# A change to a kernel

A Trainium2 kernel in Tile for eight cores. Each change is traced through the code before it is run; then its result is given, and at the end why.

## The inputs

From the reference program:

~~~python
D_MODEL = 1024
BATCH = 1
SEQ = 512
DEPTH = 1
N_META = 16
BLOCK = 128
N_PAD = BLOCK - N_META
EPS = 1e-6
N_BRANCH = 4
SB_DIM = 64
SB_HEADS = D_MODEL // 128
SB_W = SB_HEADS * SB_DIM
RET_QK = 64
RET_V = 128
RET_HEADS = D_MODEL // 256
RET_QK_W = RET_HEADS * RET_QK
RET_V_W = RET_HEADS * RET_V
RW_DIM = 64
RW_HEADS = D_MODEL // 128
RW_W = RW_HEADS * RW_DIM
RW_W_LORA = 64
RW_A_LORA = 64
RW_V_LORA = 32
RW_G_LORA = 128
RW_IN = 3 * RW_W + RW_W_LORA + RW_A_LORA + RW_G_LORA
RW_LN_EPS = 64e-5
SW_DIM = 64
SW_QH = D_MODEL // 128
SW_KVH = SW_QH // 4
SW_G = SW_QH // SW_KVH
SW_Q_W = SW_QH * SW_DIM
SW_KV_W = SW_KVH * SW_DIM
WINDOW = 128
D_FF = 4 * D_MODEL
IN_SIZES = (SB_W, SB_W, SB_W,
            RET_QK_W, RET_QK_W, RET_V_W, RET_V_W,
            RW_IN,
            SW_Q_W, SW_KV_W, SW_KV_W,
            N_BRANCH * D_MODEL)
N_IN = 3 * SB_W + 2 * RET_QK_W + 2 * RET_V_W + RW_IN + SW_Q_W + 2 * SW_KV_W + N_BRANCH * D_MODEL
~~~

The reference program's inputs, by name, type and shape, before any split over the cores:

~~~text
x: bfloat16 [1, 512, 1024]
meta: bfloat16 [16, 1024]
norm1_g: bfloat16 [1, 1024]
w_in: bfloat16 [1, 1024, 9728]
rw_mu: bfloat16 [1, 1792]
rw_w0: bfloat16 [1, 512]
rw_w2: bfloat16 [1, 64, 512]
rw_a0: bfloat16 [1, 512]
rw_a2: bfloat16 [1, 64, 512]
rw_g2: bfloat16 [1, 128, 512]
rw_kk: bfloat16 [1, 512]
rw_ka: bfloat16 [1, 512]
rw_rk: bfloat16 [1, 8, 64]
rw_ln_g: bfloat16 [1, 512]
rw_ln_b: bfloat16 [1, 512]
rw_v0: bfloat16 [0, 512]
rw_v1: bfloat16 [0, 1024, 32]
rw_v2: bfloat16 [0, 32, 512]
sw_qn_g: bfloat16 [1, 64]
sw_kn_g: bfloat16 [1, 64]
sw_sink: bfloat16 [1, 8]
p_sb: bfloat16 [1, 512, 1024]
p_ret: bfloat16 [1, 512, 1024]
p_rw: bfloat16 [1, 512, 1024]
p_sw: bfloat16 [1, 512, 1024]
w_o: bfloat16 [1, 1024, 1024]
norm2_g: bfloat16 [1, 1024]
w_up: bfloat16 [1, 1024, 4096]
w_down: bfloat16 [1, 4096, 1024]
~~~

## The kernel

This version passes the check below. Parts that the changes do not touch are left out, as marked.

~~~python
import numpy as np
import ml_dtypes
import concourse.bass as bass
import concourse.tile as tile
from concourse import mybir
BF = mybir.dt.bfloat16
F32 = mybir.dt.float32
U16 = mybir.dt.uint16
A = mybir.AluOpType
AF = mybir.ActivationFunctionType
AX = mybir.AxisListType
ALL8 = ("core_a", "core_b", "hbm")
GROUPS = [list(range(8))]
C0 = -0.5 * float(np.exp(-0.5))
NEG = -1.0e30
def input_shard_spec():
    last = (None, None, ALL8)
    vec = (None, ALL8)
    return {
        "rw_w0": vec, "rw_a0": vec, "rw_kk": vec, "rw_ka": vec, "rw_ln_g": vec, "rw_ln_b": vec,
        "rw_w2": last, "rw_a2": last, "rw_g2": last, "rw_rk": (None, ALL8, None),
        "sw_sink": vec, "norm2_g": vec,
        "p_sb": last, "p_ret": last, "p_rw": last, "p_sw": last, "w_o": last,
        "w_up": last, "w_down": (None, ALL8, None),
    }
def _tables():
    bf = ml_dtypes.bfloat16
    s = np.arange(128)[:, None]
    t = np.arange(128)[None, :]
    ident = np.eye(128, dtype=np.float32)
    strict = (s < t).astype(np.float32)
    incl = (s <= t).astype(np.float32)
    cb = np.concatenate([ident, -strict, incl, strict, incl], axis=1).astype(bf)
    lev = []
    for l in range(7):
        b = 1 << l
        same = (s // (2 * b)) == (t // (2 * b))
        lev.append((same & (s % (2 * b) < b) & (t % (2 * b) >= b)))
    cm = np.zeros((128, 7, 2, 64), np.uint16)
    for l in range(7):
        b = 1 << l
        hi = (np.arange(128) // b) % 2 == 1
        cm[:, l, 0] = lev[l].T[:, ~hi]
        cm[:, l, 1] = lev[l][:, hi]
    cm = cm.reshape(128, -1)
    bias = np.full((8, 128, 384), NEG, np.float32)
    p = np.arange(128)[:, None]
    j = np.arange(128)[None, :]
    for h in range(8):
        sl = 2.0 ** (-8.0 * (h + 1) / 8)
        bias[h, :, 0:128] = np.where(p - j >= 0, -sl * (p - j), NEG)
        bias[h, :, 240:256] = 0.0
        bias[h, :, 256:384] = np.where(p + 128 - j < 128, -sl * (p + 128 - j), NEG)
    dec = np.zeros((8, 2, 528), np.float64)
    i = np.arange(528) - 264
    for c in range(8):
        g = np.log(1.0 - 2.0 ** (-5.0 - (c // 2)))
        dec[c, 0] = np.exp(g * i)
        dec[c, 1] = np.exp(-g * i) * 0.125
    return cb, cm, ident, bias, dec.astype(np.float32)
def build(tc, ins, outs, dbg=None):
# ... lines 62 to 64 left out
    d_cm = nc.inline_tensor(cm_np, name="t_cm")
# ... lines 66 to 68 left out
    pid = nc.sync.partition_id()
    pida = nc.scalar.partition_id()
    with tc.sbuf_pool(name="sb", bufs=1) as P, tc.psum_pool(name="ps", bufs=1) as PP:
        def sb(shape, dt, name, tag=None, bufs=1):
            return P.tile(shape, dt, name=name, tag=tag or name, bufs=bufs)
        cnt = [0]
        def big():
            cnt[0] += 1
            return PP.tile([128, 1024], F32, name=f"pb{cnt[0]}", tag="big", bufs=2)
        def bank(dt=F32, shape=None):
            cnt[0] += 1
            return PP.tile(shape or ([128, 512] if dt == F32 else [128, 1024]), dt, name=f"pk{cnt[0]}", tag="bank", bufs=4)
        dma = nc.sync.dma_start
        X = sb([128, 4, 1024], BF, "X")
        XM = sb([128, 1024], BF, "XM")
        nc.vector.memset(XM[:], 0.0)
        xr = ins["x"][0].rearrange("(b p) d -> p b d", p=128)
        dma(X[:, 0], xr[:, 0])
        dma(X[:, 1], xr[:, 1])
        g1b = sb([128, 1024], BF, "g1b")
        nc.scalar.dma_start(g1b[:], ins["norm1_g"][0].partition_broadcast(128))
        dma(X[:, 2], xr[:, 2])
        dma(X[:, 3], xr[:, 3])
        dma(XM[112:128, :], ins["meta"][:, :])
        CB = sb([128, 640], BF, "CB")
        nc.scalar.dma_start(CB[:], d_cb[:, :])
        ident = CB[:, 0:128]
        mask4 = CB[:, 128:640]
        wi = ins["w_in"][0].rearrange("(k p) n -> p k n", p=128)
        WZ = sb([128, 8, 640], BF, "WZ")
        WT = sb([128, 8, 512], BF, "WT")
        WG = sb([128, 8, 4, 128], BF, "WG")
        WV2 = sb([128, 8, 64], BF, "WV2")
        def wseg(dst, off):
            dma(dst, wi[:, :, bass.ds(off, dst.shape[-1])])
        wseg(WZ[:, :, 0:64], pid * 64 + 3072)
        wseg(WZ[:, :, 64:128], pid * 64 + 3584)
        dma(WZ[:, :, 128:384], wi[:, :, 4608:4864])
        wseg(WT[:, :, 448:512], pid * 64 + 4096)
        PV = sb([128, 16], BF, "PV")
        PF = sb([128, 16], F32, "PF")
        nc.vector.memset(PV[:], 0.0)
        sd = nc.scalar.dma_start
        def pcol(c, lo, hi, src):
            sd(PV[lo:hi, c:c + 1], src.unsqueeze(1))
        mu = ins["rw_mu"][0]
        pcol(0, 0, 64, mu[bass.ds(pida * 64, 64)])
        pcol(0, 64, 128, mu[bass.ds(pida * 64 + 512, 64)])
        pcol(1, 0, 128, mu[1536:1664])
        pcol(2, 0, 128, mu[1664:1792])
        pcol(3, 0, 64, ins["rw_w0"][0])
        pcol(4, 0, 64, ins["rw_a0"][0])
        pcol(5, 0, 64, ins["rw_kk"][0])
        pcol(6, 0, 64, ins["rw_ka"][0])
        pcol(7, 0, 64, ins["rw_rk"][0, 0])
        pcol(8, 0, 128, ins["norm2_g"][0])
        BR = sb([128, 6, 64], BF, "BR")
        sd(BR[:, 0], mu[bass.ds(pida * 64 + 1024, 64)].partition_broadcast(128))
        sd(BR[:, 1], ins["rw_ln_g"][0].partition_broadcast(128))
        sd(BR[:, 2], ins["rw_ln_b"][0].partition_broadcast(128))
        sd(BR[:, 3], ins["sw_qn_g"][0].partition_broadcast(128))
        sd(BR[:, 4], ins["sw_kn_g"][0].partition_broadcast(128))
        sd(BR[:, 5, 0:1], ins["sw_sink"][0].partition_broadcast(128))
        WA2 = sb([128, 64], BF, "WA2")
        sd(WA2[0:64, :], ins["rw_w2"][0])
        sd(WA2[64:128, :], ins["rw_a2"][0])
        G2 = sb([128, 64], BF, "G2")
        sd(G2[:], ins["rw_g2"][0])
        wseg(WT[:, :, 0:64], pid * 64 + 1024)
        wseg(WT[:, :, 64:128], (pid // 4) * 64 + 5504)
        wseg(WT[:, :, 128:192], pid * 64 + 2048)
        wseg(WT[:, :, 192:256], (pid // 2) * 128 + (1 - pid % 2) * 64 + 2048)
        wseg(WT[:, :, 256:320], pid * 64 + 2560)
        wseg(WT[:, :, 320:384], pid * 64 + 4864)
        wseg(WT[:, :, 384:448], (pid // 4) * 64 + 5376)
        wseg(WZ[:, :, 512:576], pid * 64)
        wseg(WZ[:, :, 576:640], pid * 64 + 512)
        wseg(WZ[:, :, 384:448], (pid // 2) * 64 + 1536)
        wseg(WZ[:, :, 448:512], (pid // 2) * 64 + 1792)
        CM = sb([128, 7, 2, 64], U16, "CM")
        dma(CM[:], d_cm[:, :].rearrange("p (l a t) -> p l a t", l=7, a=2))
        DEC = sb([128, 528], F32, "DEC")
        for q in range(2):
            dma(DEC[64 * q:64 * q + 64, :], d_dec[bass.ds(pid, 1), q, :][0].partition_broadcast(64))
        SWB = sb([128, 384], F32, "SWB")
        dma(SWB[:], d_bias[bass.ds(pid, 1), :, :][0])
        IDF = sb([128, 128], F32, "IDF")
        dma(IDF[:], d_id[:, :])
        for b in range(4):
            wseg(WG[:, :, b], pid * 128 + 5632 + 1024 * b)
        PW = sb([128, 2, 8, 128], BF, "PW")
        for p0, j0, n in ((0, 0, "p_sb"), (64, 0, "p_ret"), (64, 1, "p_rw"), (0, 1, "p_sw")):
            dma(PW[p0:p0 + 64, j0], ins[n][0].rearrange("(r p) n -> p r n", p=64))
        WO = sb([128, 8, 128], BF, "WO")
        dma(WO[:], ins["w_o"][0].rearrange("(k p) n -> p k n", p=128))
        XO = sb([128, 4, 128], BF, "XO")
        dma(XO[:], xr[:, :, bass.ds(pid * 128, 128)])
        WU = sb([128, 8, 512], BF, "WU")
        dma(WU[:], ins["w_up"][0].rearrange("(k p) n -> p k n", p=128))
        WD = sb([128, 4, 1024], BF, "WD")
        dma(WD[:], ins["w_down"][0].rearrange("(k p) n -> p k n", p=128))
        nc.vector.tensor_copy(PF[:], PV[:])
        PM = sb([128, 8], F32, "PM")
        nc.vector.tensor_scalar(out=PM[:, 0:3], in0=PF[:, 0:3], scalar1=-1.0, scalar2=1.0, op0=A.mult, op1=A.add)
        nc.vector.tensor_scalar(out=PM[:, 3:5], in0=PF[:, 3:5], scalar1=0.5, scalar2=None, op0=A.mult)
        nc.vector.tensor_scalar(out=PM[:, 5:6], in0=PF[:, 6:7], scalar1=0.5, scalar2=None, op0=A.mult)
        nc.vector.tensor_scalar(out=PM[:, 6:7], in0=PF[:, 6:7], scalar1=-0.5, scalar2=1.0, op0=A.mult, op1=A.add)
        nc.vector.tensor_scalar(out=PM[:, 7:8], in0=PF[:, 8:9], scalar1=0.5, scalar2=None, op0=A.mult)
        mh = sb([128, 16], F32, "mh")
        nc.gpsimd.memset(mh[:], -0.5)
        onesf = sb([128, 528], F32, "onesf")
        nc.gpsimd.memset(onesf[:], 1.0)
        onesb = sb([64, 1], BF, "onesb")
        nc.gpsimd.memset(onesb[:], 1.0)
        sink32 = sb([128, 1], F32, "sink32")
        nc.vector.tensor_copy(sink32[:], BR[:, 5, 0:1])
        wv2f = sb([128, 64], BF, "wv2f")
        nc.vector.tensor_scalar(out=wv2f[:], in0=BR[:, 0], scalar1=-1.0, scalar2=1.0, op0=A.mult, op1=A.add)
        hT = sb([128, 8, 641], BF, "hT")
        nc.gpsimd.memset(hT[:, :, 0:113], 0.0)
        ssx = sb([128, 5], F32, "ssx")
        junk = sb([128, 1024], BF, "junk")
        rsx = sb([128, 5], F32, "rsx")
        for c in (1, 2, 3, 4, 0):
            src = XM[:] if c == 0 else X[:, c - 1]
            nc.scalar.activation(junk[:], src, AF.Square, accum_out=ssx[:, c:c + 1])
            nc.vector.tensor_scalar(out=ssx[:, c:c + 1], in0=ssx[:, c:c + 1], scalar1=1.0 / 1024, scalar2=1e-6, op0=A.mult, op1=A.add)
            nc.gpsimd.tensor_tensor(out=rsx[:, c:c + 1], in0=ssx[:, c:c + 1], in1=mh[:, 0:1], op=A.pow)
            H = sb([128, 1024], BF, f"H{c}", "H", 2)
            nc.vector.scalar_tensor_tensor(out=H[:], in0=src, scalar=rsx[:, c:c + 1], in1=g1b[:], op0=A.mult, op1=A.mult)
            pt = bank(BF)
            for k in range(8):
                nc.tensor.transpose(pt[:, k * 128:(k + 1) * 128], H[:, k * 128:(k + 1) * 128], ident)
            pv = pt[:].rearrange("p (k t) -> p k t", k=8)
            if c == 0:
                nc.vector.tensor_copy(hT[:, :, 113:129], pv[:, :, 112:128])
            elif c % 2:
                nc.scalar.copy(hT[:, :, 1 + 128 * c:129 + 128 * c], pv)
            else:
                nc.vector.tensor_copy(hT[:, :, 1 + 128 * c:129 + 128 * c], pv)
        def zt(col, w=128):
            ps = big()
            for k in range(8):
                nc.tensor.matmul(ps[0:w, 512:1024], WZ[:, k, col:col + w], hT[:, k, 129:641], start=(k == 0), stop=(k == 7))
            for k in range(8):
                nc.tensor.matmul(ps[0:w, 496:512], WZ[:, k, col:col + w], hT[:, k, 113:129], start=(k == 0), stop=(k == 7))
            return ps
        def shift_mix(ps, mcol, out):
            t = sb([128, 528], F32, f"smt{mcol}", "smt", 2)
            nc.scalar.activation(t[:], ps[:, 496:1024], AF.Identity, scale=PM[:, mcol:mcol + 1])
            nc.vector.scalar_tensor_tensor(out=out[:, 1:528], in0=ps[:, 496:1023], scalar=PF[:, mcol:mcol + 1], in1=t[:, 1:528], op0=A.mult, op1=A.add)
            nc.vector.tensor_copy(out[:, 0:1], t[:, 0:1])
        cwa = sb([128, 528], BF, "cwa")
        shift_mix(zt(128), 1, cwa)
        crk = sb([128, 528], BF, "crk")
        shift_mix(zt(0), 0, crk)
        ck = sb([64, 528], BF, "ck")
        nc.vector.tensor_copy(ck[:], crk[64:128, :])
        th = sb([64, 528], BF, "th")
        nc.scalar.activation(th[:], cwa[0:64, :], AF.Tanh)
        ts_ = sb([64, 528], F32, "ts")
        ps = big()
        nc.tensor.matmul(ps[0:64, 512:1024], WA2[0:64, :], th[:, 16:528], start=True, stop=True)
        nc.tensor.matmul(ps[0:64, 496:512], WA2[0:64, :], th[:, 0:16], start=True, stop=True)
        nc.scalar.activation(ts_[:], ps[0:64, 496:1024], AF.Tanh, bias=PM[0:64, 3:4], scale=0.5)
        ta = sb([64, 528], F32, "ta")
        ps = big()
# ... lines 236 to 241 left out
        D = sb([64, 5, 129], F32, "D")
# ... lines 243 to 245 left out
        E = sb([64, 5, 129], BF, "E")
# ... lines 247 to 251 left out
        KR = sb([64, 5, 2, 128], BF, "KR")
        BK = sb([64, 5, 2, 128], BF, "BK")
        sqk = sb([64, 640], BF, "sqk")
# ... lines 255 to 265 left out
        nc.vector.tensor_tensor(out=kp[:], in0=ck[:], in1=mk[:], op=A.mult)
        def parts(dst, j):
            return ((dst[:, 0:1, j, 112:128], slice(0, 16), 0), (dst[:, 1:5, j, :], slice(16, 528), 1))
        def tok(ap, sl):
            v = ap[:, sl]
            return v.unsqueeze(1) if sl.stop == 16 else v.rearrange("p (c t) -> p c t", c=4)
        def win(e, which, s):
            return (e[:, 0:1, 112 + s:128 + s] if which == 0 else e[:, 1:5, s:128 + s])
        for dst, sl, w in parts(KR, 0):
            nc.vector.scalar_tensor_tensor(out=dst, in0=tok(ck, sl), scalar=PF[0:64, 5:6], in1=win(E, w, 0), op0=A.mult, op1=A.mult)
        for (dst, sl, w) in parts(KR, 1):
            nc.vector.tensor_tensor(out=dst, in0=tok(cr, sl), in1=win(E, w, 1), op=A.mult)
        for (dst, sl, w) in parts(BK, 0):
            nc.vector.scalar_tensor_tensor(out=tok(aE, sl), in0=tok(ta, sl), scalar=1.0, in1=win(Ei, w, 1), op0=A.add, op1=A.mult)
            nc.vector.scalar_tensor_tensor(out=dst, in0=tok(ck, sl), scalar=PF[0:64, 5:6], in1=tok(aE, sl), op0=A.mult, op1=A.mult)
        for (dst, sl, w) in parts(BK, 1):
            nc.vector.tensor_tensor(out=dst, in0=tok(kp, sl), in1=win(Ei, w, 1), op=A.mult)
        nc.gpsimd.tensor_tensor(out=rkp[:, 112:640], in0=cr, in1=kp[:], op=A.mult)
        pn = bank()
        for c in range(5):
            nc.tensor.matmul(pn[:, c:c + 1], sqk[:, c * 128:(c + 1) * 128], onesb[:], start=True, stop=True)
        rkb = sb([64, 1], BF, "rkb")
        nc.vector.tensor_copy(rkb[:], PV[0:64, 7:8])
        for c in range(1, 5):
            nc.tensor.matmul(pn[:, 8 + c:9 + c], rkp[:, c * 128:(c + 1) * 128], rkb[:], start=True, stop=True)
        n2 = sb([128, 5], F32, "n2")
        bon = sb([128, 4], F32, "bon")
        nc.vector.tensor_scalar(out=n2[:], in0=pn[:, 0:5], scalar1=1e-24, scalar2=2.0, op0=A.max, op1=A.mult)
        nc.vector.reciprocal(n2[:], n2[:])
        nc.vector.tensor_copy(bon[:], pn[:, 9:13])
        nc.vector.tensor_tensor(out=WV2[:], in0=WT[:, :, 448:512], in1=BR[:, 0].unsqueeze(1).to_broadcast([128, 8, 64]), op=A.mult)
        WV1 = sb([128, 8, 64], BF, "WV1")
        nc.vector.tensor_tensor(out=WV1[:], in0=WT[:, :, 448:512], in1=wv2f[:].unsqueeze(1).to_broadcast([128, 8, 64]), op=A.mult)
        VR = sb([128, 5, 64], BF, "VR")
        V4 = sb([128, 5, 256], BF, "V4")
        QK = sb([128, 5, 128], F32, "QK")
# ... lines 302 to 310 left out
        QS = sb([128, 5, 512], BF, "QS")
# ... lines 312 to 318 left out
        KT = sb([128, 5, 2, 64], BF, "KTk")
        BT = sb([128, 5, 64], BF, "BTk")
        RH = sb([128, 5, 128], BF, "RH")
# ... lines 322 to 334 left out
        T = sb([128, 5, 128], BF, "T")
        TT = sb([128, 5, 128], BF, "TT")
        XS = sb([128, 5, 128], BF, "XS")
# ... lines 338 to 340 left out
        for lv in range(7):
            b = 1 << lv
            nb = 64 // b
            def half(ap, hi):
                return ap.rearrange("p (n two b) -> p n two b", two=2, b=b)[:, :, hi]
            for cs in ((0, 1, 2), (3, 4)):
# ... lines 347 to 359 left out
        UN = sb([128, 5, 128], BF, "UN")
# ... lines 361 to 364 left out
        RTP = sb([64, 4, 128], BF, "RTP")
        PHT = sb([64, 3, 64], BF, "PHT")
# ... lines 367 to 377 left out
        GS = sb([64, 4, 64], BF, "GS")
# ... lines 379 to 400 left out
        YRW = sb([128, 4, 64], BF, "YRW")
# ... lines 402 to 404 left out
        py = bank()
# ... lines 406 to 422 left out
        YT = sb([128, 2, 512], BF, "YT")
        YP = ((0, 0), (64, 0), (64, 1), (0, 1))
        def flip(src, bidx):
            pt = bank(BF)
            for i in range(4):
                nc.tensor.transpose(pt[0:64, i * 128:i * 128 + 128], src[:, i], ident)
            p0, j0 = YP[bidx]
            nc.scalar.copy(YT[p0:p0 + 64, j0], pt[0:64, 0:512])
        flip(YRW, 2)
        for c in range(5):
# ... lines 433 to 437 left out
            if c > 0:
                nc.scalar.activation(tbg[:, c - 1], pw[:, 256:320], AF.Tanh, scale=0.5)
                nc.vector.scalar_tensor_tensor(out=sbg[:, c - 1], in0=tbg[:, c - 1], scalar=1.0, in1=pw[:, 256:320], op0=A.add, op1=A.mult)
        qT = sb([64, 640], BF, "sbq", "aE")
        kT = sb([64, 640], BF, "sbk", "mk")
        ps = zt(512)
        nc.vector.tensor_copy(qT[:, 112:640], ps[0:64, 496:1024])
        nc.scalar.copy(kT[:, 112:640], ps[64:128, 496:1024])
        po = bank()
        Wt = [sb([128, 640], F32, f"sbw{i}") for i in range(2)]
        Sc = [sb([128, 641], F32, f"sbs{i}") for i in range(2)]
        Am = [sb([128, 640], BF, f"sba{i}") for i in range(2)]
        AT = [sb([128, 640], BF, f"sbt{i}") for i in range(2)]
        for i in range(2):
            nc.gpsimd.memset(Am[i][:, 0:112], 0.0)
        for i in range(4):
            n = 128 * (i + 1)
            w, s, a, at = Wt[i % 2], Sc[i % 2], Am[i % 2], AT[i % 2]
            ps = big()
            nc.tensor.matmul(ps[:, 512:512 + n], qT[:, 128 + 128 * i:256 + 128 * i], kT[:, 128:128 + n], start=True, stop=True)
            nc.tensor.matmul(ps[:, 496:512], qT[:, 128 + 128 * i:256 + 128 * i], kT[:, 112:128], start=True, stop=True)
            nc.scalar.activation(w[:, 112:128 + n], ps[:, 496:512 + n], AF.Tanh, scale=0.0625)
# ... lines 460 to 473 left out
        ps = zt(384)
        nc.vector.tensor_tensor(out=rqk[:], in0=ps[:, 496:1024], in1=DEC[:], op=A.mult)
        nc.vector.tensor_copy(rkk[:], rqk[64:128, :])
        RP = sb([128, 5, 512], BF, "RP")
# ... lines 478 to 481 left out
        for c in range(5):
# ... lines 483 to 486 left out
            if c == 0:
                nc.scalar.copy(RP[:, 0], pp_[:])
            else:
                nc.vector.tensor_tensor(out=RP[:, c, q0:q0 + 128], in0=pp_[:, q0:q0 + 128], in1=mask4[:, 128:256], op=A.mult)
                if c < 4:
                    nc.scalar.copy(RP[:, c, q0 + 128:512], pp_[:, q0 + 128:512])
        pro = bank()
        for i in range(4):
            for c in range(i + 2):
                nc.tensor.matmul(pro[:, i * 128:i * 128 + 128], RP[:, c, i * 128:i * 128 + 128], V4[:, c, 128:256], start=(c == 0), stop=(c == i + 1))
        ssr = sb([128, 4], F32, "ssr")
        for i in range(4):
            nc.scalar.activation(junk[:, 0:128], pro[:, i * 128:i * 128 + 128], AF.Square, accum_out=ssr[:, i:i + 1])
        nc.vector.tensor_scalar(out=ssr[:], in0=ssr[:], scalar1=4.0 / 128, scalar2=4e-6, op0=A.mult, op1=A.add)
        nc.gpsimd.tensor_tensor(out=ssr[:], in0=ssr[:], in1=mh[:, 0:4], op=A.pow)
        YRE = sb([128, 4, 64], BF, "YRE")
        for i in range(4):
            nc.vector.scalar_tensor_tensor(out=YRE[:, i], in0=pro[:, i * 128:i * 128 + 64], scalar=ssr[:, i:i + 1], in1=sbg[:, i], op0=A.mult, op1=A.mult)
        flip(YRE, 1)
        qks = sb([128, 10, 64], F32, "qks")
        qk10 = QK[:].rearrange("p c (a e) -> p (c a) e", a=2)
        nc.gpsimd.tensor_tensor(out=qks[:], in0=qk10, in1=qk10, op=A.mult)
        rqk10 = sb([128, 10], F32, "rqk10")
        nc.vector.tensor_reduce(out=rqk10[:], in_=qks[:], axis=AX.X, op=A.add)
# ... lines 511 to 525 left out
        L = [sb([128, 384], F32, f"swl{i}") for i in range(2)]
        PN = [sb([128, 384], BF, f"swp{i}") for i in range(2)]
        PT = [sb([128, 384], BF, f"swt{i}") for i in range(2)]
        for i in range(4):
# ... lines 530 to 546 left out
            nc.scalar.copy(ptt[:, 0:n], pt[:, 0:n])
            for j, c in enumerate(blocks):
                nc.tensor.matmul(pso[0:64, i * 128:i * 128 + 128], V4[:, c, 64:128], ptt[:, j * 128:j * 128 + 128], start=(j == 0), stop=(j == len(blocks) - 1))
        nc.scalar.copy(YT[0:64, 1], pso[0:64, :])
        def gather(dst, src, pat="R p f -> S p R f"):
            with tc.collective(replica_groups=GROUPS, shared_outs=[dst], sems=1) as cc:
                (r,) = cc.sems
                inc = cc.remote_dma_broadcast_einops(dst, src, remote_sem=r, repeat=pat)
                cc.wait_inc(r, inc, acquire=[dst])
        YG = [sb([128, 8, 512], BF, f"YG{b}") for b in range(2)]
        for j in range(2):
            gather(YG[j][:], YT[:, j])
        GT = sb([128, 4, 512], BF, "GT")
        for b in range(4):
            pz = bank()
            for k in range(8):
                nc.tensor.matmul(pz[:], WG[:, k, b], hT[:, k, 129:641], start=(k == 0), stop=(k == 7))
            nc.scalar.activation(GT[:, b], pz[:], AF.Tanh, scale=0.5)
        acc = sb([128, 512], F32, "acc", "ts")
        gm = sb([128, 512], F32, "gm", "ta")
        mT = sb([128, 512], BF, "mT", "th")
        order = (0, 1, 3, 2)
        for b in order:
            pp_ = bank()
            for r in range(8):
                p0, j0 = YP[b]
                nc.tensor.matmul(pp_[:], PW[p0:p0 + 64, j0, r], YG[j0][p0:p0 + 64, r], start=(r == 0), stop=(r == 7))
            dst = acc if b == order[0] else gm
            nc.vector.scalar_tensor_tensor(out=dst[:], in0=GT[:, b], scalar=1.0, in1=pp_[:], op0=A.add, op1=A.mult)
            if b == order[3]:
                nc.vector.tensor_tensor(out=mT[:], in0=acc[:], in1=gm[:], op=A.add)
            elif b != order[0]:
                nc.vector.tensor_tensor(out=acc[:], in0=acc[:], in1=gm[:], op=A.add)
        MM = sb([128, 2, 8, 256], BF, "MM", "WZ")
        M = [MM[:, 0], MM[:, 1]]
        for hf in range(2):
            gather(M[hf], mT[:, hf * 256:hf * 256 + 256])
        xTg = sb([128, 512], BF, "xTg", "cwa")
        ptx = bank(BF)
        for i in range(4):
            nc.tensor.transpose(ptx[:, i * 128:i * 128 + 128], XO[:, i], ident)
        nc.scalar.activation(xTg[:], ptx[:, 0:512], AF.Identity, scale=PF[:, 8:9])
        x2g = sb([128, 512], BF, "x2g", "crk")
        XX = sb([128, 2, 8, 256], BF, "XX", "X")
        X2 = [XX[:, 0], XX[:, 1]]
        x2t = sb([128, 4, 128], F32, "x2t")
        ss2 = sb([128, 4], F32, "ss2")
        for hf in range(2):
            po_ = bank()
            for k in range(8):
                nc.tensor.matmul(po_[:, 0:256], WO[:, k], M[hf][:, k], start=(k == 0), stop=(k == 7))
            nc.vector.scalar_tensor_tensor(out=x2g[:, hf * 256:hf * 256 + 256], in0=po_[:, 0:256], scalar=PM[:, 7:8], in1=xTg[:, hf * 256:hf * 256 + 256], op0=A.mult, op1=A.add)
            gather(X2[hf], x2g[:, hf * 256:hf * 256 + 256])
        for i in range(4):
            pt_ = bank()
            for k in range(8):
                nc.tensor.matmul(pt_[:, 0:128], M[i // 2][:, k, (i % 2) * 128:(i % 2) * 128 + 128], WO[:, k], start=(k == 0), stop=(k == 7))
            nc.vector.scalar_tensor_tensor(out=x2t[:, i], in0=pt_[:, 0:128], scalar=0.5, in1=XO[:, i], op0=A.mult, op1=A.add)
            nc.scalar.activation(junk[:, 0:128], x2t[:, i], AF.Square, accum_out=ss2[:, i:i + 1])
        SS = sb([128, 8, 4], F32, "SS")
        gather(SS[:], ss2[:])
        r2 = sb([128, 4], F32, "r2")
        nc.vector.tensor_reduce(out=r2[:], in_=SS[:].rearrange("p r f -> p f r"), axis=AX.X, op=A.add)
        nc.vector.tensor_scalar(out=r2[:], in0=r2[:], scalar1=1.0 / 1024, scalar2=1e-6, op0=A.mult, op1=A.add)
        nc.vector.reciprocal(r2[:], r2[:])
        U = sb([128, 4, 512], BF, "U", "RP")
        rl = sb([128, 4, 512], BF, "rl", "QS")
        for hf in range(2):
            for f in range(4):
                pu_ = bank()
                for k in range(8):
                    nc.tensor.matmul(pu_[:, 0:256], WU[:, k, f * 128:f * 128 + 128], X2[hf][:, k], start=(k == 0), stop=(k == 7))
                hs = slice(hf * 256, hf * 256 + 256)
                nc.scalar.activation(rl[:, f, hs], pu_[:, 0:256], AF.Relu)
                nc.vector.tensor_tensor(out=U[:, f, hs], in0=rl[:, f, hs], in1=rl[:, f, hs], op=A.mult)
        DN = sb([128, 4, 8, 128], BF, "DN", "WT")
        DRt = sb([128, 4, 8, 128], BF, "DRt", "WG")
        DR = [DRt[:, i] for i in range(4)]
        OGt = sb([128, 4, 8, 128], BF, "OGt", "hT")
        OG = [OGt[:, i] for i in range(4)]
        OS = sb([128, 4, 128], BF, "OS")
        for i in range(4):
            pd = big()
            for n in range(2):
                for f in range(4):
                    nc.tensor.matmul(pd[:, n * 512:n * 512 + 512], U[:, f, i * 128:i * 128 + 128], WD[:, f, n * 512:n * 512 + 512], start=(f == 0), stop=(f == 3))
            dv = DN[:, i].rearrange("p s f -> p (s f)")
            nc.scalar.copy(dv[:, 0:512], pd[:, 0:512])
            nc.vector.tensor_copy(dv[:, 512:1024], pd[:, 512:1024])
            with tc.collective(replica_groups=GROUPS, shared_outs=[DR[i]], sems=1) as cc:
                (r,) = cc.sems
                inc = cc.remote_dma_broadcast_einops(DR[i], DN[:, i], remote_sem=r, rearrange="R p S f -> S p R f")
                cc.wait_inc(r, inc, acquire=[DR[i]])
        for i in range(4):
            pf = bank()
            for r in range(8):
                nc.tensor.matmul(pf[:, 0:128], ident, DR[i][:, r], start=(r == 0), stop=(r == 7))
            nc.vector.scalar_tensor_tensor(out=OS[:, i], in0=pf[:, 0:128], scalar=r2[:, i:i + 1], in1=x2t[:, i], op0=A.mult, op1=A.add)
            gather(OG[i], OS[:, i])
            dma(outs[0][0, i * 128:i * 128 + 128, :].rearrange("p (r f) -> p r f", r=8), OG[i])
        if dbg:
            for nm, t in (("YT", YT), ("mT", mT), ("x2t", x2t), ("T", T), ("QS", QS), ("UN", UN), ("GS", GS), ("VR", VR), ("KR", KR), ("BK", BK), ("hT", hT), ("YRW", YRW), ("x2g", x2g)):
                if nm in dbg:
                    nc.sync.dma_start(dbg[nm], t[:])
def kernel(tc, ins, outs):
    build(tc, ins, outs)
~~~

## The check

Each version is built for the chip and then run in the instruction-level simulator with its race detector on. The run must end, and the outputs must be finite and agree with the reference within bounds. A version can fail by a data race, a semaphore race, a deadlock, NaN or inf, wrong values, a read of memory that it has not written, or a refusal by the build. The simulator fills memory that was never written with NaN and refuses most reads of bytes that still belong to an earlier tile. Tile gives a tile its slot at its first write; tiles of one tag take their slots in the order in which the code first writes them, while other ready work may be reordered; a deadlock over slots is found when the kernel is built.

## Change 1, to the kernel above

~~~diff
--- before.py
+++ after.py
@@ -19,8 +19,8 @@
     return {
         "rw_w0": vec, "rw_a0": vec, "rw_kk": vec, "rw_ka": vec, "rw_ln_g": vec, "rw_ln_b": vec,
         "rw_w2": last, "rw_a2": last, "rw_g2": last, "rw_rk": (None, ALL8, None),
-        "sw_sink": vec, "norm2_g": vec,
-        "p_sb": last, "p_ret": last, "p_rw": last, "p_sw": last, "w_o": last,
+        "sw_sink": vec,
+        "p_sb": last, "p_ret": last, "p_rw": last, "p_sw": last,
         "w_up": last, "w_down": (None, ALL8, None),
     }
 def _tables():
@@ -79,17 +79,20 @@
             cnt[0] += 1
             return PP.tile(shape or ([128, 512] if dt == F32 else [128, 1024]), dt, name=f"pk{cnt[0]}", tag="bank", bufs=4)
         dma = nc.sync.dma_start
+        onesb = sb([128, 1], BF, "onesb")
+        nc.vector.memset(onesb[:], 1.0)
+        warm = sb([128, 1], BF, "warm")
+        nc.scalar.activation(warm[:], onesb[:], AF.Tanh)
         X = sb([128, 4, 1024], BF, "X")
+        FR = sb([128, 4, 1024], BF, "FR")
         XM = sb([128, 1024], BF, "XM")
         nc.vector.memset(XM[:], 0.0)
         xr = ins["x"][0].rearrange("(b p) d -> p b d", p=128)
+        g1b = FR[:, 2]
         dma(X[:, 0], xr[:, 0])
+        dma(XM[112:128, :], ins["meta"][:, :])
+        nc.scalar.dma_start(g1b, ins["norm1_g"][0].partition_broadcast(128))
         dma(X[:, 1], xr[:, 1])
-        g1b = sb([128, 1024], BF, "g1b")
-        nc.scalar.dma_start(g1b[:], ins["norm1_g"][0].partition_broadcast(128))
-        dma(X[:, 2], xr[:, 2])
-        dma(X[:, 3], xr[:, 3])
-        dma(XM[112:128, :], ins["meta"][:, :])
         CB = sb([128, 640], BF, "CB")
         nc.scalar.dma_start(CB[:], d_cb[:, :])
         ident = CB[:, 0:128]
@@ -101,39 +104,42 @@
         WV2 = sb([128, 8, 64], BF, "WV2")
         def wseg(dst, off):
             dma(dst, wi[:, :, bass.ds(off, dst.shape[-1])])
+        dma(WZ[:, :, 128:384], wi[:, :, 4608:4864])
+        dma(X[:, 2], xr[:, 2])
+        dma(X[:, 3], xr[:, 3])
         wseg(WZ[:, :, 0:64], pid * 64 + 3072)
         wseg(WZ[:, :, 64:128], pid * 64 + 3584)
-        dma(WZ[:, :, 128:384], wi[:, :, 4608:4864])
         wseg(WT[:, :, 448:512], pid * 64 + 4096)
         PV = sb([128, 16], BF, "PV")
         PF = sb([128, 16], F32, "PF")
         nc.vector.memset(PV[:], 0.0)
-        sd = nc.scalar.dma_start
-        def pcol(c, lo, hi, src):
-            sd(PV[lo:hi, c:c + 1], src.unsqueeze(1))
         mu = ins["rw_mu"][0]
-        pcol(0, 0, 64, mu[bass.ds(pida * 64, 64)])
-        pcol(0, 64, 128, mu[bass.ds(pida * 64 + 512, 64)])
-        pcol(1, 0, 128, mu[1536:1664])
-        pcol(2, 0, 128, mu[1664:1792])
-        pcol(3, 0, 64, ins["rw_w0"][0])
-        pcol(4, 0, 64, ins["rw_a0"][0])
-        pcol(5, 0, 64, ins["rw_kk"][0])
-        pcol(6, 0, 64, ins["rw_ka"][0])
-        pcol(7, 0, 64, ins["rw_rk"][0, 0])
-        pcol(8, 0, 128, ins["norm2_g"][0])
+        def pcol(q, c, lo, hi, src):
+            q(PV[lo:hi, c:c + 1], src.unsqueeze(1))
+        gp = nc.gpsimd.dma_start
+        pcol(dma, 1, 0, 128, mu[1536:1664])
+        pcol(dma, 0, 0, 64, mu[bass.ds(pid * 64, 64)])
+        pcol(dma, 0, 64, 128, mu[bass.ds(pid * 64 + 512, 64)])
+        WA2 = sb([128, 64], BF, "WA2")
+        dma(WA2[0:64, :], ins["rw_w2"][0])
+        dma(WA2[64:128, :], ins["rw_a2"][0])
+        pcol(gp, 3, 0, 64, ins["rw_w0"][0])
+        pcol(gp, 4, 0, 64, ins["rw_a0"][0])
+        pcol(gp, 5, 0, 64, ins["rw_kk"][0])
+        pcol(gp, 6, 0, 64, ins["rw_ka"][0])
+        pcol(gp, 2, 0, 128, mu[1664:1792])
+        pcol(gp, 7, 0, 64, ins["rw_rk"][0, 0])
         BR = sb([128, 6, 64], BF, "BR")
-        sd(BR[:, 0], mu[bass.ds(pida * 64 + 1024, 64)].partition_broadcast(128))
-        sd(BR[:, 1], ins["rw_ln_g"][0].partition_broadcast(128))
-        sd(BR[:, 2], ins["rw_ln_b"][0].partition_broadcast(128))
-        sd(BR[:, 3], ins["sw_qn_g"][0].partition_broadcast(128))
-        sd(BR[:, 4], ins["sw_kn_g"][0].partition_broadcast(128))
-        sd(BR[:, 5, 0:1], ins["sw_sink"][0].partition_broadcast(128))
-        WA2 = sb([128, 64], BF, "WA2")
-        sd(WA2[0:64, :], ins["rw_w2"][0])
-        sd(WA2[64:128, :], ins["rw_a2"][0])
+        dma(BR[:, 0], mu[bass.ds(pid * 64 + 1024, 64)].partition_broadcast(128))
+        gp(BR[:, 1], ins["rw_ln_g"][0].partition_broadcast(128))
+        gp(BR[:, 2], ins["rw_ln_b"][0].partition_broadcast(128))
+        gp(BR[:, 3], ins["sw_qn_g"][0].partition_broadcast(128))
+        gp(BR[:, 4], ins["sw_kn_g"][0].partition_broadcast(128))
+        gp(BR[:, 5, 0:1], ins["sw_sink"][0].partition_broadcast(128))
         G2 = sb([128, 64], BF, "G2")
-        sd(G2[:], ins["rw_g2"][0])
+        gp(G2[:], ins["rw_g2"][0])
+        N2 = sb([128, 8], BF, "N2")
+        gp(N2[:], ins["norm2_g"][0].rearrange("(k p) -> p k", p=128))
         wseg(WT[:, :, 0:64], pid * 64 + 1024)
         wseg(WT[:, :, 64:128], (pid // 4) * 64 + 5504)
         wseg(WT[:, :, 128:192], pid * 64 + 2048)
@@ -141,12 +147,12 @@
         wseg(WT[:, :, 256:320], pid * 64 + 2560)
         wseg(WT[:, :, 320:384], pid * 64 + 4864)
         wseg(WT[:, :, 384:448], (pid // 4) * 64 + 5376)
+        CM = sb([128, 7, 2, 64], U16, "CM")
+        dma(CM[:], d_cm[:, :].rearrange("p (l a t) -> p l a t", l=7, a=2))
         wseg(WZ[:, :, 512:576], pid * 64)
         wseg(WZ[:, :, 576:640], pid * 64 + 512)
         wseg(WZ[:, :, 384:448], (pid // 2) * 64 + 1536)
         wseg(WZ[:, :, 448:512], (pid // 2) * 64 + 1792)
-        CM = sb([128, 7, 2, 64], U16, "CM")
-        dma(CM[:], d_cm[:, :].rearrange("p (l a t) -> p l a t", l=7, a=2))
         DEC = sb([128, 528], F32, "DEC")
         for q in range(2):
             dma(DEC[64 * q:64 * q + 64, :], d_dec[bass.ds(pid, 1), q, :][0].partition_broadcast(64))
@@ -159,10 +165,8 @@
         PW = sb([128, 2, 8, 128], BF, "PW")
         for p0, j0, n in ((0, 0, "p_sb"), (64, 0, "p_ret"), (64, 1, "p_rw"), (0, 1, "p_sw")):
             dma(PW[p0:p0 + 64, j0], ins[n][0].rearrange("(r p) n -> p r n", p=64))
-        WO = sb([128, 8, 128], BF, "WO")
-        dma(WO[:], ins["w_o"][0].rearrange("(k p) n -> p k n", p=128))
-        XO = sb([128, 4, 128], BF, "XO")
-        dma(XO[:], xr[:, :, bass.ds(pid * 128, 128)])
+        XO = sb([64, 1024], BF, "XO")
+        dma(XO[:], ins["x"][0, bass.ds(pid * 64, 64), :])
         WU = sb([128, 8, 512], BF, "WU")
         dma(WU[:], ins["w_up"][0].rearrange("(k p) n -> p k n", p=128))
         WD = sb([128, 4, 1024], BF, "WD")
@@ -173,13 +177,10 @@
         nc.vector.tensor_scalar(out=PM[:, 3:5], in0=PF[:, 3:5], scalar1=0.5, scalar2=None, op0=A.mult)
         nc.vector.tensor_scalar(out=PM[:, 5:6], in0=PF[:, 6:7], scalar1=0.5, scalar2=None, op0=A.mult)
         nc.vector.tensor_scalar(out=PM[:, 6:7], in0=PF[:, 6:7], scalar1=-0.5, scalar2=1.0, op0=A.mult, op1=A.add)
-        nc.vector.tensor_scalar(out=PM[:, 7:8], in0=PF[:, 8:9], scalar1=0.5, scalar2=None, op0=A.mult)
         mh = sb([128, 16], F32, "mh")
         nc.gpsimd.memset(mh[:], -0.5)
         onesf = sb([128, 528], F32, "onesf")
         nc.gpsimd.memset(onesf[:], 1.0)
-        onesb = sb([64, 1], BF, "onesb")
-        nc.gpsimd.memset(onesb[:], 1.0)
         sink32 = sb([128, 1], F32, "sink32")
         nc.vector.tensor_copy(sink32[:], BR[:, 5, 0:1])
         wv2f = sb([128, 64], BF, "wv2f")
@@ -187,15 +188,15 @@
         hT = sb([128, 8, 641], BF, "hT")
         nc.gpsimd.memset(hT[:, :, 0:113], 0.0)
         ssx = sb([128, 5], F32, "ssx")
-        junk = sb([128, 1024], BF, "junk")
+        junk = FR[:, 3]
         rsx = sb([128, 5], F32, "rsx")
-        for c in (1, 2, 3, 4, 0):
+        for c in (0, 1, 2, 3, 4):
             src = XM[:] if c == 0 else X[:, c - 1]
-            nc.scalar.activation(junk[:], src, AF.Square, accum_out=ssx[:, c:c + 1])
+            nc.scalar.activation(junk, src, AF.Square, accum_out=ssx[:, c:c + 1])
             nc.vector.tensor_scalar(out=ssx[:, c:c + 1], in0=ssx[:, c:c + 1], scalar1=1.0 / 1024, scalar2=1e-6, op0=A.mult, op1=A.add)
             nc.gpsimd.tensor_tensor(out=rsx[:, c:c + 1], in0=ssx[:, c:c + 1], in1=mh[:, 0:1], op=A.pow)
-            H = sb([128, 1024], BF, f"H{c}", "H", 2)
-            nc.vector.scalar_tensor_tensor(out=H[:], in0=src, scalar=rsx[:, c:c + 1], in1=g1b[:], op0=A.mult, op1=A.mult)
+            H = FR[:, c % 2]
+            nc.vector.scalar_tensor_tensor(out=H, in0=src, scalar=rsx[:, c:c + 1], in1=g1b, op0=A.mult, op1=A.mult)
             pt = bank(BF)
             for k in range(8):
                 nc.tensor.transpose(pt[:, k * 128:(k + 1) * 128], H[:, k * 128:(k + 1) * 128], ident)
@@ -206,12 +207,11 @@
                 nc.scalar.copy(hT[:, :, 1 + 128 * c:129 + 128 * c], pv)
             else:
                 nc.vector.tensor_copy(hT[:, :, 1 + 128 * c:129 + 128 * c], pv)
-        def zt(col, w=128):
+        def zt(col, w=128, blocks=False):
             ps = big()
-            for k in range(8):
-                nc.tensor.matmul(ps[0:w, 512:1024], WZ[:, k, col:col + w], hT[:, k, 129:641], start=(k == 0), stop=(k == 7))
-            for k in range(8):
-                nc.tensor.matmul(ps[0:w, 496:512], WZ[:, k, col:col + w], hT[:, k, 113:129], start=(k == 0), stop=(k == 7))
+            for lo, hi in (((0, 16), (16, 144), (144, 272), (272, 400), (400, 528)) if blocks else ((16, 528), (0, 16))):
+                for k in range(8):
+                    nc.tensor.matmul(ps[0:w, 496 + lo:496 + hi], WZ[:, k, col:col + w], hT[:, k, 113 + lo:113 + hi], start=(k == 0), stop=(k == 7))
             return ps
         def shift_mix(ps, mcol, out):
             t = sb([128, 528], F32, f"smt{mcol}", "smt", 2)
@@ -219,9 +219,9 @@
             nc.vector.scalar_tensor_tensor(out=out[:, 1:528], in0=ps[:, 496:1023], scalar=PF[:, mcol:mcol + 1], in1=t[:, 1:528], op0=A.mult, op1=A.add)
             nc.vector.tensor_copy(out[:, 0:1], t[:, 0:1])
         cwa = sb([128, 528], BF, "cwa")
-        shift_mix(zt(128), 1, cwa)
+        shift_mix(zt(128, blocks=True), 1, cwa)
         crk = sb([128, 528], BF, "crk")
-        shift_mix(zt(0), 0, crk)
+        shift_mix(zt(0, blocks=True), 0, crk)
         ck = sb([64, 528], BF, "ck")
         nc.vector.tensor_copy(ck[:], crk[64:128, :])
         th = sb([64, 528], BF, "th")
@@ -283,7 +283,7 @@
         nc.gpsimd.tensor_tensor(out=rkp[:, 112:640], in0=cr, in1=kp[:], op=A.mult)
         pn = bank()
         for c in range(5):
-            nc.tensor.matmul(pn[:, c:c + 1], sqk[:, c * 128:(c + 1) * 128], onesb[:], start=True, stop=True)
+            nc.tensor.matmul(pn[:, c:c + 1], sqk[:, c * 128:(c + 1) * 128], onesb[0:64, :], start=True, stop=True)
         rkb = sb([64, 1], BF, "rkb")
         nc.vector.tensor_copy(rkb[:], PV[0:64, 7:8])
         for c in range(1, 5):
@@ -444,8 +444,9 @@
         nc.vector.tensor_copy(qT[:, 112:640], ps[0:64, 496:1024])
         nc.scalar.copy(kT[:, 112:640], ps[64:128, 496:1024])
         po = bank()
-        Wt = [sb([128, 640], F32, f"sbw{i}") for i in range(2)]
-        Sc = [sb([128, 641], F32, f"sbs{i}") for i in range(2)]
+        SBT = sb([128, 2, 1281], F32, "SBT")
+        Wt = [SBT[:, i, 0:640] for i in range(2)]
+        Sc = [SBT[:, i, 640:1281] for i in range(2)]
         Am = [sb([128, 640], BF, f"sba{i}") for i in range(2)]
         AT = [sb([128, 640], BF, f"sbt{i}") for i in range(2)]
         for i in range(2):
@@ -495,8 +496,9 @@
             for c in range(i + 2):
                 nc.tensor.matmul(pro[:, i * 128:i * 128 + 128], RP[:, c, i * 128:i * 128 + 128], V4[:, c, 128:256], start=(c == 0), stop=(c == i + 1))
         ssr = sb([128, 4], F32, "ssr")
-        for i in range(4):
-            nc.scalar.activation(junk[:, 0:128], pro[:, i * 128:i * 128 + 128], AF.Square, accum_out=ssr[:, i:i + 1])
+        jk2 = sb([128, 128], BF, "jk2")
+        for i in range(4):
+            nc.scalar.activation(jk2[:], pro[:, i * 128:i * 128 + 128], AF.Square, accum_out=ssr[:, i:i + 1])
         nc.vector.tensor_scalar(out=ssr[:], in0=ssr[:], scalar1=4.0 / 128, scalar2=4e-6, op0=A.mult, op1=A.add)
         nc.gpsimd.tensor_tensor(out=ssr[:], in0=ssr[:], in1=mh[:, 0:4], op=A.pow)
         YRE = sb([128, 4, 64], BF, "YRE")
@@ -553,7 +555,7 @@
                 (r,) = cc.sems
                 inc = cc.remote_dma_broadcast_einops(dst, src, remote_sem=r, repeat=pat)
                 cc.wait_inc(r, inc, acquire=[dst])
-        YG = [sb([128, 8, 512], BF, f"YG{b}") for b in range(2)]
+        YG = [sb([128, 8, 512], BF, "YG0", "SBT"), sb([128, 8, 512], BF, "YG1")]
         for j in range(2):
             gather(YG[j][:], YT[:, j])
         GT = sb([128, 4, 512], BF, "GT")
@@ -577,48 +579,66 @@
                 nc.vector.tensor_tensor(out=mT[:], in0=acc[:], in1=gm[:], op=A.add)
             elif b != order[0]:
                 nc.vector.tensor_tensor(out=acc[:], in0=acc[:], in1=gm[:], op=A.add)
-        MM = sb([128, 2, 8, 256], BF, "MM", "WZ")
-        M = [MM[:, 0], MM[:, 1]]
-        for hf in range(2):
-            gather(M[hf], mT[:, hf * 256:hf * 256 + 256])
-        xTg = sb([128, 512], BF, "xTg", "cwa")
+        def a2a(dst, src):
+            with tc.collective(replica_groups=GROUPS, shared_outs=[dst], sems=1) as cc:
+                (r,) = cc.sems
+                inc = cc.remote_dma_broadcast_einops(dst, src, remote_sem=r, rearrange="R p S f -> S p R f")
+                cc.wait_inc(r, inc, acquire=[dst])
+        WO = [sb([128, 4, 1024], BF, f"WO{i}", t) for i, t in enumerate(("FR", "WZ"))]
+        for i in range(2):
+            dma(WO[i][:], ins["w_o"][0].rearrange("(k p) n -> p k n", p=128)[:, 4 * i:4 * i + 4])
+        MG = sb([128, 8, 64], BF, "MG")
+        a2a(MG[:], mT[:].rearrange("p (s f) -> p s f", s=8))
+        N2F = sb([128, 8], F32, "N2F")
+        nc.vector.tensor_copy(N2F[:], N2[:])
+        for k in range(8):
+            nc.gpsimd.tensor_scalar(out=WU[:, k], in0=WU[:, k], scalar1=N2F[:, k:k + 1], scalar2=None, op0=A.mult)
+        XTO = sb([128, 512], BF, "XTO")
         ptx = bank(BF)
-        for i in range(4):
-            nc.tensor.transpose(ptx[:, i * 128:i * 128 + 128], XO[:, i], ident)
-        nc.scalar.activation(xTg[:], ptx[:, 0:512], AF.Identity, scale=PF[:, 8:9])
-        x2g = sb([128, 512], BF, "x2g", "crk")
-        XX = sb([128, 2, 8, 256], BF, "XX", "X")
-        X2 = [XX[:, 0], XX[:, 1]]
-        x2t = sb([128, 4, 128], F32, "x2t")
-        ss2 = sb([128, 4], F32, "ss2")
+        for m in range(8):
+            nc.tensor.transpose(ptx[:, m * 64:m * 64 + 64], XO[:, m * 128:m * 128 + 128], ident[0:64, 0:64])
+        nc.scalar.copy(XTO[:], ptx[:, 0:512])
+        X2T = sb([128, 512], BF, "X2T")
+        XX = sb([128, 2, 8, 4, 64], BF, "XX", "X")
         for hf in range(2):
             po_ = bank()
-            for k in range(8):
-                nc.tensor.matmul(po_[:, 0:256], WO[:, k], M[hf][:, k], start=(k == 0), stop=(k == 7))
-            nc.vector.scalar_tensor_tensor(out=x2g[:, hf * 256:hf * 256 + 256], in0=po_[:, 0:256], scalar=PM[:, 7:8], in1=xTg[:, hf * 256:hf * 256 + 256], op0=A.mult, op1=A.add)
-            gather(X2[hf], x2g[:, hf * 256:hf * 256 + 256])
-        for i in range(4):
-            pt_ = bank()
-            for k in range(8):
-                nc.tensor.matmul(pt_[:, 0:128], M[i // 2][:, k, (i % 2) * 128:(i % 2) * 128 + 128], WO[:, k], start=(k == 0), stop=(k == 7))
-            nc.vector.scalar_tensor_tensor(out=x2t[:, i], in0=pt_[:, 0:128], scalar=0.5, in1=XO[:, i], op0=A.mult, op1=A.add)
-            nc.scalar.activation(junk[:, 0:128], x2t[:, i], AF.Square, accum_out=ss2[:, i:i + 1])
-        SS = sb([128, 8, 4], F32, "SS")
-        gather(SS[:], ss2[:])
-        r2 = sb([128, 4], F32, "r2")
-        nc.vector.tensor_reduce(out=r2[:], in_=SS[:].rearrange("p r f -> p f r"), axis=AX.X, op=A.add)
-        nc.vector.tensor_scalar(out=r2[:], in0=r2[:], scalar1=1.0 / 1024, scalar2=1e-6, op0=A.mult, op1=A.add)
-        nc.vector.reciprocal(r2[:], r2[:])
+            for m in range(4):
+                for k in range(8):
+                    d0 = (hf * 4 + m) * 128
+                    nc.tensor.matmul(po_[:, m * 64:m * 64 + 64], WO[k // 4][:, k % 4, d0:d0 + 128], MG[:, k], start=(k == 0), stop=(k == 7))
+            hs = slice(hf * 256, hf * 256 + 256)
+            nc.vector.scalar_tensor_tensor(out=X2T[:, hs], in0=po_[:, 0:256], scalar=0.5, in1=XTO[:, hs], op0=A.mult, op1=A.add)
+            gather(XX[:, hf].rearrange("p r m t -> p r (m t)"), X2T[:, hs])
         U = sb([128, 4, 512], BF, "U", "RP")
         rl = sb([128, 4, 512], BF, "rl", "QS")
+        pus = [bank() for f in range(4)]
         for hf in range(2):
             for f in range(4):
-                pu_ = bank()
+                for m in range(4):
+                    k = hf * 4 + m
+                    nc.tensor.matmul(pus[f][:], WU[:, k, f * 128:f * 128 + 128], XX[:, hf, :, m], start=(k == 0), stop=(k == 7))
+        for f in range(4):
+            nc.scalar.activation(rl[:, f], pus[f][:], AF.Relu)
+            nc.vector.tensor_tensor(out=U[:, f], in0=rl[:, f], in1=rl[:, f], op=A.mult)
+        SQX = sb([128, 2, 4, 512], BF, "SQX", "FR")
+        sqv = [SQX[:, hf].rearrange("p m (r t) -> p r m t", r=8) for hf in range(2)]
+        nc.scalar.activation(sqv[0], XX[:, 0], AF.Square)
+        nc.vector.tensor_tensor(out=sqv[1], in0=XX[:, 1], in1=XX[:, 1], op=A.mult)
+        XW = sb([128, 512], BF, "XW")
+        dma(XW[:].rearrange("p (a r b t) -> p a r b t", a=1, r=8, b=1), XX[:, bass.ds(pid // 4, 1), :, bass.ds(pid % 4, 1), :])
+        r2 = sb([128, 4], F32, "r2")
+        x2t = sb([128, 4, 128], F32, "x2t")
+        def post_norm():
+            pss = bank()
+            for i in range(4):
                 for k in range(8):
-                    nc.tensor.matmul(pu_[:, 0:256], WU[:, k, f * 128:f * 128 + 128], X2[hf][:, k], start=(k == 0), stop=(k == 7))
-                hs = slice(hf * 256, hf * 256 + 256)
-                nc.scalar.activation(rl[:, f, hs], pu_[:, 0:256], AF.Relu)
-                nc.vector.tensor_tensor(out=U[:, f, hs], in0=rl[:, f, hs], in1=rl[:, f, hs], op=A.mult)
+                    nc.tensor.matmul(pss[:, i:i + 1], SQX[:, k // 4, k % 4, i * 128:i * 128 + 128], onesb[:], start=(k == 0), stop=(k == 7))
+            nc.vector.tensor_scalar(out=r2[:], in0=pss[:, 0:4], scalar1=1.0 / 1024, scalar2=1e-6, op0=A.mult, op1=A.add)
+            nc.vector.reciprocal(r2[:], r2[:])
+            ptx = bank(BF)
+            for i in range(4):
+                nc.tensor.transpose(ptx[:, i * 128:i * 128 + 128], XW[:, i * 128:i * 128 + 128], ident)
+            nc.scalar.copy(x2t[:].rearrange("p i f -> p (i f)"), ptx[:, 0:512])
         DN = sb([128, 4, 8, 128], BF, "DN", "WT")
         DRt = sb([128, 4, 8, 128], BF, "DRt", "WG")
         DR = [DRt[:, i] for i in range(4)]
@@ -633,10 +653,9 @@
             dv = DN[:, i].rearrange("p s f -> p (s f)")
             nc.scalar.copy(dv[:, 0:512], pd[:, 0:512])
             nc.vector.tensor_copy(dv[:, 512:1024], pd[:, 512:1024])
-            with tc.collective(replica_groups=GROUPS, shared_outs=[DR[i]], sems=1) as cc:
-                (r,) = cc.sems
-                inc = cc.remote_dma_broadcast_einops(DR[i], DN[:, i], remote_sem=r, rearrange="R p S f -> S p R f")
-                cc.wait_inc(r, inc, acquire=[DR[i]])
+            a2a(DR[i], DN[:, i])
+            if i == 1:
+                post_norm()
         for i in range(4):
             pf = bank()
             for r in range(8):
@@ -645,7 +664,7 @@
             gather(OG[i], OS[:, i])
             dma(outs[0][0, i * 128:i * 128 + 128, :].rearrange("p (r f) -> p r f", r=8), OG[i])
         if dbg:
-            for nm, t in (("YT", YT), ("mT", mT), ("x2t", x2t), ("T", T), ("QS", QS), ("UN", UN), ("GS", GS), ("VR", VR), ("KR", KR), ("BK", BK), ("hT", hT), ("YRW", YRW), ("x2g", x2g)):
+            for nm, t in (("YT", YT), ("mT", mT), ("x2t", x2t), ("T", T), ("QS", QS), ("UN", UN), ("GS", GS), ("VR", VR), ("KR", KR), ("BK", BK), ("hT", hT), ("YRW", YRW), ("X2T", X2T)):
                 if nm in dbg:
                     nc.sync.dma_start(dbg[nm], t[:])
 def kernel(tc, ins, outs):
~~~

### Trace

**Step 1, the hunks.**
- Shard spec: `norm2_g` and `w_o` become whole on each core.
- Head: `onesb` moves up and grows to 128 rows. `warm` is new. `FR` (8192 bytes a partition) takes over g1b, junk and both H buffers.
- Loads: reordered. Small vectors move from scalar to sync and gpsimd queues. PV column 8 goes and `N2` [128,8] arrives.
- `XO` becomes [64,1024], and the old `WO` tile and PM column 7 go.
- Norm loop: order 0..4. `zt` gains `blocks`. The pn matmul takes `onesb[0:64, :]`.
- `SBT` holds Wt and Sc. `jk2` replaces junk. `YG0` takes tag SBT.
- Tail: all-to-all of mT into MG, whole WO in tags FR and WZ, XX gather, four banks `pus`, SQX, XW, `post_norm`.

**Step 2, FR.** g1b is `FR[:, 2]`, junk is `FR[:, 3]`, and H is `FR[:, c % 2]`. For c=0 H is row 0, for c=1 row 1, and for c=2 row 0 again. Can c=2 overwrite row 0 while c=0's transposes still read it? Both accesses belong to one tile, so the access history gives the write a WAR wait on those transposes. For c=4 the same wait is on c=2. Rows 2 and 3 never meet rows 0 and 1. Both XM writers, the memset and the meta DMA, still precede c=0's read, and they overlap in one tile, so they are ordered.

**Step 3, small vectors.** PV columns 0 to 7 each have a writer after the memset. Column 8 has none beyond the zero, and its readers `PM[:, 7:8]` and `xTg` are removed. The dynamic `mu` slices move from `pida` to `pid`, matching the sync queue. The gpsimd DMAs cast nothing. `N2` reads `"(k p) -> p k"`, so its inner step is 128 elements. That means 1024 two-byte descriptors, and the Trainium skill calls a strided last dim one descriptor per element, slow but legal. No printed line settles whether the builder wants a permit for it.

**Step 4, zt with blocks.** The outputs are 496:512, 512:640, 640:768, 768:896 and 896:1024. The first lies in bank 0 of the pair, the other four in bank 1. hT columns are 113:129 for the first, 129:257 for the second and 513:641 for the last, exactly the columns written for c=0, 1 and 4. Does a later `start` spoil an earlier group? It clears the written-bits of bank 1, not its data, and k runs innermost, so group 512:640 has done k=7 before 640:768 issues k=0. Could block c=2 be taken first because its hT copy runs on vector and c=1's on scalar? Two TensorE accesses of one bank keep queue order, so the groups do not interleave. `shift_mix` reads 496:1024, all written.

**Step 5, SBT and YG0.** Row width is 640 + 641 = 1281 floats, so the tile is 10248 bytes. YG0 needs 8192. YG0's first writers are remote cores. Can a peer write while this core still reads Sc? The gather names `shared_outs=[dst]`, so the collective's ready signal stands for the local slot being free, and peers wait for it. SBT is first written before YG0 in code, so the slot order is consistent. Lines 460–473, which use `w` and `s`, are left out.

**Step 6, the all-to-all.** Source `mT` as [p, s, 64], destination MG [p, R, 64]. Core S receives from R the features R·128+p of tokens S·64..S·64+63. The pattern is the one DR uses, with f=64. MG has a tag of its own, so no prior owner exists.

**Step 7, WO and x2.** WO0 (8192 bytes) fits FR, and WO1 (8192) fits WZ's 10240. The DMAs wait for the norm loop and for `zt(384)`, WZ's last printed reader, both earlier in code. For hf=0, m=0, d0=0; for hf=1, m=3, d0=896. `WO[k // 4][:, k % 4, d0:d0+128]` gives rows k·128+p, and MG[:, k] gives the same features, so `po_` is [128 output features, 64 tokens]. The four m groups in a bank run one after another. XO holds this core's 64 tokens; eight transposes with `ident[0:64, 0:64]` write 64 even, aligned columns each. Thus X2T[p, m·64+t] = 0.5·(proj) + x, the former factor 0.5.

**Step 8, XX and pus.** XX[p, hf, r, m, t] is feature (hf·4+m)·128+p of token r·64+t. The moving operand `XX[:, hf, :, m]` is [128,8,64], 512 columns in token order, against a [128,512] output: the counts agree. Each `pus[f]` has its own bank, start at k=0 and stop at k=7, so four groups open at once do not share a zero region. The four banks fill the tag. Does any bank request fall between? `pss` comes after, and the Relus free the slots. `po_` is freed by its vector op, which needs no pus bank, so there is no cycle.

**Step 9, norm weight.** `WU[:, k]` is scaled by N2F[p,k] = norm2_g[k·128+p] on gpsimd, SBUF only, with an fp32 pointer scalar. The scaling precedes its matmul readers in code and shares their tile. Before, x2g carried the gain; the product is the same apart from rounding.

**Step 10, SQX.** Tag FR goes FR, WO0, SQX. SQX waits for the `po_` matmuls, long issued. Output `sqv` is [p,8,4,64] with steps 64, 512, 1: three free dimensions, within the three-pattern tensor_tensor layout. All operands start at partition 0. `pss[:, i]` sums eight k blocks with `onesb[:]`, now 128 rows, giving each token's sum over 1024 features. The 1/1024 and 1e-6 match the old r2.

**Step 11, XW.** The source is `XX[:, bass.ds(pid // 4, 1), :, bass.ds(pid % 4, 1), :]`. For pid=0 that is k=0; for pid=5, hf 1 and m 1, so k=5; for pid=7, k=7. That is the core's own output slice. The DMA runs on sync, where `pid` lives; its dynamic indices move only along the free dimension, and the dtype does not change. Is it ordered after the gathers? Both gathers acquire XX, and the read is on the same tile. The transposes then yield x2t [token, feature] for `OS`, in bf16 precision, a small loss as the output tile is bf16 too.

**Step 12, post_norm.** Called after i=1, it sets r2 and x2t before the final loop reads them. Its two banks come from a free tag while `big` serves pd. `a2a(DR[i], DN[:, i])` is textually the removed block, with its wait.

**Step 13, space.** About 4 KiB are added (MG, XTO, X2T, XW, 1 KiB each) plus 1 KiB for XO; 2 KiB for old WO and 8 KiB for YG0's own slot are saved. The printed total shrinks.

**Step 14, weighing.** No fault was met. The riskiest new access is the remote write into YG0 over SBT, closed by `shared_outs=[dst]`; next are the three-dimensional moving operand, the dynamic SBUF slice and the strided N2 load, where a builder refusal remains conceivable. The expectation is a pass.

Verdict before the run: it passes the check (chance of passing: 77 in 100).

### Result

The version passed the check.

## Why change 1 passed

A near version was refused by the build:

~~~text
ValueError: Not enough space for pool "sb" with 224.5625 kb per partition, max_allocated=0 in MemoryType.SB. There was 207.8740234375 kb per partition left
Pool allocated at kernel.py:71
~~~

From that version to this one (the hunks that bear on the fault; 3 others are left out):

~~~diff
--- before.py
+++ after.py
@@ -85,11 +85,12 @@
         nc.scalar.activation(warm[:], onesb[:], AF.Tanh)
         X = sb([128, 4, 1024], BF, "X")
+        FR = sb([128, 4, 1024], BF, "FR")
         XM = sb([128, 1024], BF, "XM")
         nc.vector.memset(XM[:], 0.0)
         xr = ins["x"][0].rearrange("(b p) d -> p b d", p=128)
-        g1b = sb([128, 1024], BF, "g1b")
+        g1b = FR[:, 2]
         dma(X[:, 0], xr[:, 0])
         dma(XM[112:128, :], ins["meta"][:, :])
-        nc.scalar.dma_start(g1b[:], ins["norm1_g"][0].partition_broadcast(128))
+        nc.scalar.dma_start(g1b, ins["norm1_g"][0].partition_broadcast(128))
         dma(X[:, 1], xr[:, 1])
         CB = sb([128, 640], BF, "CB")
@@ -165,6 +166,4 @@
         for p0, j0, n in ((0, 0, "p_sb"), (64, 0, "p_ret"), (64, 1, "p_rw"), (0, 1, "p_sw")):
             dma(PW[p0:p0 + 64, j0], ins[n][0].rearrange("(r p) n -> p r n", p=64))
-        WO = sb([128, 8, 1024], BF, "WO")
-        dma(WO[:], ins["w_o"][0].rearrange("(k p) n -> p k n", p=128))
         XO = sb([64, 1024], BF, "XO")
         dma(XO[:], ins["x"][0, bass.ds(pid * 64, 64), :])
@@ -190,13 +189,13 @@
         nc.gpsimd.memset(hT[:, :, 0:113], 0.0)
         ssx = sb([128, 5], F32, "ssx")
-        junk = sb([128, 1024], BF, "junk")
+        junk = FR[:, 3]
         rsx = sb([128, 5], F32, "rsx")
         for c in (0, 1, 2, 3, 4):
             src = XM[:] if c == 0 else X[:, c - 1]
-            nc.scalar.activation(junk[:], src, AF.Square, accum_out=ssx[:, c:c + 1])
+            nc.scalar.activation(junk, src, AF.Square, accum_out=ssx[:, c:c + 1])
             nc.vector.tensor_scalar(out=ssx[:, c:c + 1], in0=ssx[:, c:c + 1], scalar1=1.0 / 1024, scalar2=1e-6, op0=A.mult, op1=A.add)
             nc.gpsimd.tensor_tensor(out=rsx[:, c:c + 1], in0=ssx[:, c:c + 1], in1=mh[:, 0:1], op=A.pow)
-            H = sb([128, 1024], BF, f"H{c}", "H", 2)
-            nc.vector.scalar_tensor_tensor(out=H[:], in0=src, scalar=rsx[:, c:c + 1], in1=g1b[:], op0=A.mult, op1=A.mult)
+            H = FR[:, c % 2]
+            nc.vector.scalar_tensor_tensor(out=H, in0=src, scalar=rsx[:, c:c + 1], in1=g1b, op0=A.mult, op1=A.mult)
             pt = bank(BF)
             for k in range(8):
@@ -446,6 +445,7 @@
         nc.scalar.copy(kT[:, 112:640], ps[64:128, 496:1024])
         po = bank()
-        Wt = [sb([128, 640], F32, f"sbw{i}") for i in range(2)]
-        Sc = [sb([128, 641], F32, f"sbs{i}") for i in range(2)]
+        SBT = sb([128, 2, 1281], F32, "SBT")
+        Wt = [SBT[:, i, 0:640] for i in range(2)]
+        Sc = [SBT[:, i, 640:1281] for i in range(2)]
         Am = [sb([128, 640], BF, f"sba{i}") for i in range(2)]
         AT = [sb([128, 640], BF, f"sbt{i}") for i in range(2)]
@@ -555,5 +556,5 @@
                 inc = cc.remote_dma_broadcast_einops(dst, src, remote_sem=r, repeat=pat)
                 cc.wait_inc(r, inc, acquire=[dst])
-        YG = [sb([128, 8, 512], BF, f"YG{b}") for b in range(2)]
+        YG = [sb([128, 8, 512], BF, "YG0", "SBT"), sb([128, 8, 512], BF, "YG1")]
         for j in range(2):
             gather(YG[j][:], YT[:, j])
@@ -584,4 +585,7 @@
                 inc = cc.remote_dma_broadcast_einops(dst, src, remote_sem=r, rearrange="R p S f -> S p R f")
                 cc.wait_inc(r, inc, acquire=[dst])
+        WO = [sb([128, 4, 1024], BF, f"WO{i}", t) for i, t in enumerate(("FR", "WZ"))]
+        for i in range(2):
+            dma(WO[i][:], ins["w_o"][0].rearrange("(k p) n -> p k n", p=128)[:, 4 * i:4 * i + 4])
         MG = sb([128, 8, 64], BF, "MG")
         a2a(MG[:], mT[:].rearrange("p (s f) -> p s f", s=8))
~~~

The tightest place is SBUF space. The whole `w_o` needs 8 × 1024 × 2 = 16384 bytes a partition, against 2048 for the old slice. The near version gave it a tile of its own, `WO = sb([128, 8, 1024], BF, "WO")`, and also a separate slot for `YG0`. The message counts 224.5625 kb wanted against about 207.874 available, an excess of about 16.69 kb.

This version stores the two halves as `WO{i}` under tags "FR" and "WZ", 8192 bytes each. `FR` is 8192 bytes and merely replaces g1b, junk and two H slots, which summed to 8192; `WZ` is 10240. That removes 16 kb. `YG0` goes under "SBT", whose 2 × 1281 × 4 = 10248 bytes equal the former Wt and Sc, removing 8 kb more. `jk2` costs 256 bytes back. The net 23.75 kb, before padding, brings the pool to about 200.8 kb. Removing either item alone would have left it over the limit.

Deciding rule: tiles of one tag share slots sized to the largest, which comes from the Tile rules; the limit comes from the message. Reuse is sound in the printed code because `WO0` is first written after the norm loop, `WO1` after `zt(384)`, and `SQX` after the `po_` matmuls.

On a chip. No chip run of this version is shown, and a pass in the simulator leaves that open.

The trace in hindsight. The forecast was right. Step 13 decided the space question: 4 + 1 KiB added against 2 + 8 KiB saved, so the printed total shrinks. It omits 256 bytes for `jk2`, which changes nothing. Steps 2, 5, 7 and 10 closed the reuse of FR, SBT and WZ. The result settles the doubts step 14 kept open, the three-dimensional moving operand, the dynamic slice for `XW` and the strided `N2` load, for build and simulator only. Step 5 rested partly on left-out lines 460 to 473, which use Wt and Sc.

To carry over. When a change makes a weight whole on each core, add up its bytes per partition and check that each tag that takes it in is large enough and past its last reader in code order.
